# A change to a kernel

A Trainium2 kernel in raw Bass. Each change is traced through the code before it is run; then its result is given, and at the end why.

## The inputs

From the reference program:

~~~python
D_MODEL = 1024
BATCH = 1
SEQ = 512
DEPTH = 1
CHUNK = 64
Q_BLOCK = 128
SB_HEADS = 8
SB_HEAD_DIM = 64
SB_WIDTH = SB_HEADS * SB_HEAD_DIM
HG_HEADS = 4
HG_HEAD_DIM = 128
HG_WIDTH = HG_HEADS * HG_HEAD_DIM
N_BRANCH = 2
D_FF = 4 * D_MODEL
IN_COLS = 3 * SB_WIDTH + 4 * HG_WIDTH + N_BRANCH * D_MODEL
EPS = 1e-6
DEPTH_2 = 2
GRID_W = 64
CTX_LEN = 256
N_MIXERS = 2
N_A = (DEPTH_2 + 1) // 2
N_B = DEPTH_2 // 2
MLA_HEADS = 8
QK_NOPE = 128
QK_ROPE = 64
V_DIM = 128
QK_DIM = QK_NOPE + QK_ROPE
Q_LORA = 384
KV_LORA = 256
ROPE_THETA = 10000.0
GM_CHUNK = 128
GM_GROUPS = 8
GM_HALF = 2 * D_MODEL
GM_GROUP_DIM = GM_HALF // GM_GROUPS
FFN_HIDDEN = 4 * D_MODEL
N_MOD = 6
_drawn_inputs = setup_inputs
def setup_inputs(seed=0):
    out = dict(first_inputs(seed))
    for name, value in second_inputs(seed + 1).items():
        if name != "x":
            out[name + "_2"] = value
    return out
def setup_inputs(seed=0):
    import zlib
    import numpy as np
    out = dict(_drawn_inputs(seed))
    spreads = {}
    factors = {'b_gate': 6.064,
     'lb_logits': 2.766,
     'hg_norm_g': 3.349,
     'ctx_2': 4.913,
     'norm_mix_g_2': 3.259,
     'mla_q_a_norm_2': 8.0,
     'mla_kv_a_norm_2': 8.0,
     'mla_q_norm_2': 8.0,
     'mla_k_norm_2': 8.0,
     'gm_ln_g_2': 5.454,
     'gm_ln_b_2': 24.207,
     'gm_bs_2': 5.698,
     'norm_ffn_g_2': 4.561}
    for name, (base, spread) in spreads.items():
        noise = np.random.default_rng([zlib.crc32(name.encode()), seed]).standard_normal(out[name].shape)
        drawn = base * np.exp(spread * noise) if base else spread * noise
        out[name] = __import__('jax').numpy.asarray(drawn.astype(out[name].dtype))
    for name, factor in factors.items():
        out[name] = (out[name] * factor).astype(out[name].dtype)
    return out
~~~

## The kernel

This version passes the check below. Parts that the changes do not touch are left out, as marked.

~~~python
from contextlib import ExitStack
import concourse.bass as bass
from concourse import mybir
P = 128
T = 512
TC = 256
TK = T + TC
KT = 8
NC4 = T // P
SB_HEADS = 8
HG_HEADS = 4
MLA_HEADS = 8
EPS = 1e-6
D_MODEL = 1024
UNIT = 1024
W_SLOTS = 4
RAW_SLOTS = 4
CHUNK_UNITS = 2
HGRN_LEVELS = (64, 32, 16, 8, 4, 2, 1)
ADA_CHUNKS = 28
# ... lines 21 to 33 left out
FIRST = {}
_at = 0
for _name, _n in STREAM:
    FIRST[_name] = _at
# ... lines 38 to 48 left out
N_VECS = _at
# ... lines 50 to 54 left out
N_CONST_A = _at
# ... lines 56 to 59 left out
N_CONST_B = _at
def build_program(nc, weights, ada, x_t, ctx_t, vecs_in, const_a, const_b, ident_in, ws_t, bs_in, out):
    ctx = ExitStack()
    with ctx:
        KB = 1024
        a0 = (nc.sbuf_base + 31) // 32 * 32
        def at(name, off, cols, dt=F32):
            return nc.alloc_sbuf_tensor_at(name, [P, cols], dt, offset=a0 + off)
# ... lines 68 to 70 left out
        XH0, HH0, HL0, H0 = 64 * KB, 96 * KB, 112 * KB, 128 * KB
        M0 = 144 * KB
        x_hi = at("x_hi", XH0, KT * T, F32R)
        x_lo = at("x_lo", XH0 + 16 * KB, KT * T, F32R)
# ... lines 75 to 82 stand in the diff
        ones = at("ones", S0, P)
        ident = at("ident", S0 + 512, P)
        neg_ones = at("neg_ones", S0 + 1024, P)
        vecs = at("vecs", S0 + 1536, N_VECS)
        mods = at("mods", S0 + 1536 + 4 * N_VECS + 12, 4 * ADA_CHUNKS)
        derived = at("derived", S0 + 1536 + 4 * N_VECS + 12 + 448, 120)
        cst_a = at("cst_a", M0, N_CONST_A)
# ... lines 90 to 108 left out
        ada_w = at("ada_w", M0, 2 * 4096)
# ... lines 110 to 112 left out
        cst_b = at("cst_b", M0, N_CONST_B)
# ... lines 114 to 119 left out
        ctxx = at("ctxx", M0 + 36 * KB, KT * TC)
# ... lines 121 to 123 left out
        kpe_sq = at("kpe_sq", M0 + 32 * KB, TK)
        q_sq = at("q_sq", M0 + 36 * KB, 3 * T)
        q_rp = at("q_rp", M0 + 42 * KB, 2 * T)
        k_sq = at("k_sq", M0 + 46 * KB, TK)
        k_r = at("k_r", M0 + 49 * KB, TK)
        q_tmp = at("q_tmp", HH0 + 24 * KB, T)
        c_hi = at("c_hi", HH0, KT * TC, F32R)
        c_lo = at("c_lo", HH0 + 8 * KB, KT * TC, F32R)
        qn = at("qn", XH0, MLA_HEADS * T)
        qr = at("qr", XH0 + 16 * KB, 4 * T)
        kr_a = at("kr_a", XH0 + 24 * KB, 2 * TK)
        kn = at("kn", HH0, MLA_HEADS * TK)
# ... lines 136 to 141 left out
        wst = at("wst", M0 + 32 * KB, KT * P)
        rs_b = at("rs_b", M0 + 36 * KB, KT * P)
        bs_b = at("bs_b", M0 + 40 * KB, KT * P)
        extra = at("extra", M0 + 44 * KB, 16 * P)
        g_u = at("g_u", M0 + 52 * KB, T)
# ... lines 147 to 159 stand in the diff
               "off_score", "off_kept", "ho_out", "ho_sq", "ho_total", "ho_log", "ho_scale", "ho_norm",
               "hg_sig", "hg_gate", "ho_high", "ho_low"]
# ... lines 162 to 171 left out
        sem = {n: ctx.enter_context(nc.semaphore(n)) for n in names}
        def v(name, j=0, n=1):
            o = VECS[name][0] + j
            return vecs[:, o:o + n]
        def tile(t, j, w=T):
            return t[:, j * w:(j + 1) * w]
        D_C, D_CC, D_LB, D_OLB, D_GAIN, D_RQ, D_AT = 0, 8, 16, 20, 24, 64, 96
        def dcol(o, n=1):
            return derived[:, o:o + n]
        def mod_col(layer, part, j):
            fb = part * KT + j
            chunk = fb // 4
            return (layer * 2 + chunk // 6) * 4 * ADA_PER_IT + (chunk % 6) * 4 + fb % 4
# ... lines 185 to 187 left out
        def mcol(c):
            return mods[:, c:c + 1]
# ... lines 190 to 194 left out
        def firsts(table):
            n, found = 0, {}
            for name, k in table:
                found[name] = n
                n += k
            found["end"] = n
# ... lines 201 to 227 stand in the diff
                for s in range(RAW_SLOTS):
                    sp.wait_ge(sem["w_ready"], r * 8 - 8 + 2 * s + 2)
                    load_chunk(r * RAW_SLOTS + s, s)
            for c in range(rounds * RAW_SLOTS, n_chunks):
                sp.wait_ge(sem["w_ready"], 2 * (c - RAW_SLOTS) + 2)
                load_chunk(c, c % RAW_SLOTS)
        @block.gpsimd
        def _(pool):
            def split_unit(u, k, first=False):
                if k % 2 == 0:
                    slot = k // 2
                    pool.wait_ge(sem["raw_in%d" % slot], (u - k) * 2 + 16)
                src = raw[:, k * UNIT:(k + 1) * UNIT]
# ... lines 241 to 257 left out
        def _(pe):
# ... lines 259 to 264 left out
            def group(dst, u, parts, first=True, last=True, new_unit=True, each=None, ready=None):
                if new_unit:
                    start_unit(u, ready)
                n = len(parts)
                for i, (j, hi, lo) in enumerate(parts):
                    if each is not None:
                        each(i)
                    m = pe.matmul(dst, w(w_hi, u, j), lo, start=first and i == 0, stop=False)
                    if new_unit and i == 0:
                        m.then_inc(sem["unit_started"], 1)
                    pe.matmul(dst, w(w_hi, u, j), hi, start=False, stop=False)
                    m = pe.matmul(dst, w(w_lo, u, j), hi, start=False, stop=last and i == n - 1)
                return m
            def a_bank(n):
                wait_pos(pe, "a_free", n - 3)
                return ps[:, n % 4, :]
            def d_bank(n):
                wait_pos(pe, "d_free", n - 1)
                return ps[:, 4 + n % 2, :]
            def x_parts(hi=x_hi, lo=x_lo, k=KT, w_=T, first_tile=0):
                return [(first_tile + j, tile(hi, j, w_), tile(lo, j, w_)) for j in range(k)]
            def stat(name, w_=T):
                i = NI[name]
# ... lines 288 to 298 stand in the diff
                    pe.wait_ge(sem["n_done"], NT[name] + i + 1)
                return each
# ... lines 301 to 326 left out
                                m.then_inc(sem["a_full"], 1)
            pe.wait_ge(sem["ones_set"], 2)
# ... lines 329 to 341 left out
                    pe.wait_ge(sem["a_free"], A["hg_f"])
# ... lines 343 to 375 left out
            def cst(name, j=0, n=P):
                if name == "neg_one":
# ... lines 378 to 383 stand in the diff
                    sb_scores(h + 1)
# ... lines 385 to 387 left out
            for j in range(4):
                group(a_bank(A["hg_f"] + j), FIRST["hg_f"] + j, x_parts()).then_inc(sem["a_full"], 1)
# ... lines 390 to 392 left out
            pe.wait_ge(sem["a_free"], A["merge"])
            pe.wait_ge(sem["d_free"], D["hg_g"])
# ... lines 395 to 402 left out
                        pe.wait_ge(sem["d_free"], D["hg_q"] + 4)
# ... lines 404 to 470 left out
            def feed_forward(name, norm, n_ff, with_ada):
                u0, a0_, d0_ = FIRST[name], A[name], D[name]
                with pe.Fori(0, 4) as it:
                    for j in range(8):
                        n = a0_ + it * 8 + j
                        pe.wait_ge(sem["a_free"], n - 3)
                        parts = x_parts()
                        group(ps[:, (a0_ + j) % 4, :], u0 + j, parts, ready=u0 + it * 16 + j,
                              each=norm_waits(norm) if j == 0 else None).then_inc(sem["a_full"], 1)
                    for j in range(8):
                        n = d0_ + it * 8 + j
                        pe.wait_ge(sem["d_free"], n - 1)
                        def hidden(i):
                            pe.wait_ge(sem["f_low"], it * 8 + n_ff * 32 + i + 1)
                        group(ps[:, 4 + (d0_ + j) % 2, :], u0 + 8 + j, x_parts(h_hi, h_lo),
                              ready=u0 + it * 16 + 8 + j, each=hidden if j == 0 else None)\
                            .then_inc(sem["d_full"], 1)
                    if with_ada:
                        pe.wait_ge(sem["ada_step"], it * 8 * ADA_PER_IT + 8 * ADA_PER_IT)
                        pe.wait_ge(sem["bank7_free"], it + 1)
                        for c in range(4 * ADA_PER_IT):
                            m = pe.matmul(ps[:, 7, c:c + 1], ada_acc[:, c * P:(c + 1) * P], ones[:, 0:1],
                                          start=True, stop=True)
                        m.then_inc(sem["ada_cols"], 1)
# ... lines 495 to 515 stand in the diff
                m = None
                for k in range(3):
                    t = 3 * b + k
                    u = FIRST["q_b"] + t // 8
                    if b == 0:
                        pe.wait_ge(sem["n_done"], NT["cq"] + k + 1)
# ... lines 522 to 527 stand in the diff
                        own = cst_b[:, CONSTS["half"][0] + hh:CONSTS["half"][0] + hh + 1]
# ... lines 529 to 548 left out
                        pe.wait_ge(sem["n_done"], NT["ck"] + 2)
                    group(dst, FIRST["k_b"] + h // 4, parts, new_unit=(h % 4 == 0 and half == 0))\
                        .then_inc(sem["a_full"], 1)
                pe.wait_ge(sem["a_free"], A["k_b"] + 2 * h + 2)
# ... lines 553 to 580 left out
                    m.then_inc(sem["a_full"], 1)
# ... lines 582 to 587 left out
                    pe.wait_ge(sem["a_free"], A["ff1"])
# ... lines 589 to 630 left out
            for j in range(KT):
                group(d_bank(D["mla_o"] + j), FIRST["mla_o"] + j, x_parts(o_hi, o_lo),
                      each=attended if j == 0 else None).then_inc(sem["d_full"], 1)
            pe.wait_ge(sem["o_low"], MLA_HEADS)
            stat("ffn0")
# ... lines 636 to 647 stand in the diff
                pe.wait_ge(sem["n_done"], NT["mix1"] + k + 1)
            token_major(FIRST["gm_v"], A["gm_v"], 4)
            for half in range(2):
                for j in range(8):
                    f = half * 8 + j
# ... lines 653 to 658 stand in the diff
                                      gv[:, c * 2048 + f * P:c * 2048 + (f + 1) * P],
                                      wst[:, (f // 2) * P:(f // 2 + 1) * P], start=True, stop=True)
                    m.then_inc(sem["d_full"], 1)
                def mixed(i, half=half):
                    pe.wait_ge(sem["gu_low"], half * 8 + i + 1)
# ... lines 664 to 673 stand in the diff
            xs = (lambda j: tile(x_hi, j), lambda j: tile(x_lo, j))
            gain = lambda n: (lambda j: dcol(D_GAIN + 8 * n + j))
# ... lines 676 to 683 stand in the diff
                       (lambda j: tile(cq_hi, j), lambda j: tile(cq_lo, j))),
                "ck": (lambda j: tile(ck_raw, j, TK), TK, 256, lambda j: v("kv_a_norm", j), None,
                       (lambda j: tile(ck_hi, j, TK), lambda j: tile(ck_lo, j, TK))),
                "ffn0": (main, T, 1024, gain(2), lambda j: mcol(mod_col(0, 3, j)), xs),
# ... lines 688 to 695 stand in the diff
            return ps[:, b:b + 2, :].rearrange("p b t -> p (b t)")
# ... lines 697 to 702 left out
        def _(act):
            def ordered(s, value):
                act.wait_ge(sem[s], value)
            def copy(out_, in_):
# ... lines 707 to 726 stand in the diff
                pieces = [(6, 0, min(w_, T))] + ([(7, T, w_)] if w_ > T else [])
                for bank, lo_, hi_ in pieces:
                    m = act.activation(n_r[:, lo_:hi_], ps[:, bank, 0:hi_ - lo_], ACT.Ln, bias=EPS,
# ... lines 730 to 738 stand in the diff
                    if shift is None:
                        m = copy(dst[0](j), t)
                    else:
                        m = act.activation(dst[0](j), t, ACT.Identity, bias=shift(j))
                    m.then_inc(sem["n_high"], 1)
            def a_tile(n):
                act.wait_ge(sem["a_full"], n + 1)
# ... lines 746 to 749 left out
            def copy_out(n, dst, scale=None):
# ... lines 751 to 753 left out
                else:
# ... lines 755 to 761 stand in the diff
                copy_out(A["sb_qk"] + 4 + j, tile(sb_k, j))
# ... lines 763 to 770 left out
                m.then_inc(sem["act_order"], 1)
                ordered("act_order", 2 * h + 1)
                act.activation(sb_e[:, :], sb_e[:, :], ACT.Exp, scale=-1.0).then_inc(sem["act_order"], 1)
# ... lines 774 to 797 left out
            act.activation(dcol(D_OLB, 4), dcol(D_LB, 4), ACT.Sigmoid, scale=-1.0).then_inc(sem["act_order"], 1)
# ... lines 799 to 805 left out
                act.activation(tile(hg_k, j), t, ACT.Sigmoid, scale=-1.0).then_inc(sem["a_free"], 1)
# ... lines 807 to 813 left out
                act.wait_ge(sem["d_free"], D["hg_q"] + j + 1)
# ... lines 815 to 835 left out
            act.dma_start(hres[:, :], x_t).then_inc(sem["x_loaded"], 16)
# ... lines 837 to 844 left out
                    act.wait_ge(sem["d_free"], D["hg_g"] + j - 1)
# ... lines 846 to 848 left out
            for j in range(KT):
                for g, name in enumerate(("gate_a", "gate_b")):
# ... lines 851 to 854 left out
                    if j >= 2:
                        act.wait_ge(sem["d_free"], D["merge"] + 2 * (j - 2) + g + 1)
                    act.activation(tile(m_t, (j % 2) * 2 + g), t, ACT.Sigmoid, bias=v(name, j))\
                        .then_inc(sem["a_free"], 1)
# ... lines 859 to 876 stand in the diff
                        act.activation(tile(f_r, j % 2), ps[:, (a0_ + j) % 4, :], ACT.Relu)\
                            .then_inc(sem["a_free"], 1)
                        act.wait_ge(sem["a_free"], n + a0_ + 1)
                        act.wait_ge(sem["d_full"], it * 8 + d0_)
                        act.activation(tile(h_hi, j), tile(f_r, j % 2), ACT.Square).then_inc(sem["f_high"], 1)
                    if with_ada:
# ... lines 883 to 896 stand in the diff
            for j in range(3):
                n = A["kv_a"] + 2 * j
# ... lines 899 to 908 stand in the diff
                t = a_tile(A["q_b"] + b)
# ... lines 910 to 918 left out
                act.activation(tile(q_sq, w_in), t, ACT.Square).then_inc(sem["a_free"], 1)
# ... lines 920 to 928 left out
                    act.activation(k_sq[:, lo_:hi_], t, ACT.Square).then_inc(sem["a_free"], 1)
# ... lines 930 to 934 left out
                    .then_inc(sem["act_order"], 1)
# ... lines 936 to 946 left out
            def at_exp(s):
# ... lines 948 to 952 left out
                act.activation(tile(at_p, s % 2, TK), ps_pair(b)[:, 0:TK], ACT.Exp,
                               bias=dcol(D_AT + 4 * (s % 2) + 1), scale=dcol(D_RQ + s),
                               accum_out=dcol(D_AT + 4 * (s % 2) + 2)).then_inc(sem["s_exp"], 1)
            def at_copy(s):
# ... lines 957 to 959 left out
                for half in range(2):
                    act.wait_ge(sem["t_full"], 2 * s + half + 1)
                    dst = at_pt[:, half * 3 * T:(half + 1) * 3 * T].rearrange("p (k t) -> p k t", k=3)
                    src = ps[:, 4 + half, 0:3 * P].rearrange("p (k t) -> p k t", k=3)
# ... lines 964 to 968 left out
            for s in range(4 * MLA_HEADS):
# ... lines 970 to 972 left out
                if s % 4 == 1 and s > 4:
# ... lines 974 to 984 stand in the diff
                    n = A["gm_v"] + cb * 4 + c
                    act.activation(gv[:, c * 2048 + cb * T:c * 2048 + (cb + 1) * T], a_tile(n), ACT.Gelu)\
                        .then_inc(sem["a_free"], 1)
# ... lines 988 to 990 left out
            act.activation(var, var, ACT.Ln, bias=EPS).then_inc(sem["gv_log"], 1)
            ordered("gv_log", 1)
            act.activation(var, var, ACT.Exp, scale=-0.5).then_inc(sem["gv_rstd"], 1)
            for half in range(2):
                for j in range(8):
                    f = half * 8 + j
                    t = a_tile(A["gm_u"] + f)
# ... lines 998 to 1001 left out
                    act.activation(g_u[:, :], t, ACT.Gelu).then_inc(sem["a_free"], 1)
                    act.wait_ge(sem["gu_mul"], f + 1)
# ... lines 1004 to 1010 stand in the diff
                act.dma_start(out[:, j * T:(j + 1) * T], tile(hres, j)).then_inc(sem["stored"], 16)
            act.wait_ge(sem["stored"], 16 * KT)
        @block.vector
        def _(dve):
            class Order:
                n = 0
            def ordered(ins):
# ... lines 1018 to 1043 stand in the diff
                    if j + 1 < k:
                        scaled(j + 1)
                    dve.wait_ge(sem["n_high"], NH[name] + j + 1)
                    high = dst[0](j).bitcast(F32)
                    if shift is None:
                        m = dve.tensor_tensor(dst[1](j), norm_t(name, j), high, ALU.subtract)
                    else:
# ... lines 1051 to 1056 stand in the diff
            dve.memset(ones[:, :], 1.0).then_inc(sem["ones_set"], 1)
            dve.memset(neg_ones[:, :], -1.0).then_inc(sem["ones_set"], 1)
# ... lines 1059 to 1065 stand in the diff
                    dve.wait_ge(sem["sp_decay"], h - 1)
                o = (h % 2) * 1280
# ... lines 1068 to 1098 left out
                dve.wait_ge(sem["a_free"], A["hg_f"] + j + 1)
# ... lines 1100 to 1104 left out
                    .then_inc(sem["d_free"], 1)
# ... lines 1106 to 1161 left out
                    .then_inc(sem["d_free"], 1)
                dve.wait_ge(sem["d_free"], D["hg_g"] + j + 1)
# ... lines 1164 to 1167 left out
            for j in range(KT):
                for g in range(2):
                    n = 2 * j + g
                    dve.wait_ge(sem["a_free"], A["merge"] + n + 1)
# ... lines 1172 to 1175 left out
                        .then_inc(sem["d_free"], 1)
                dve.wait_ge(sem["d_free"], D["merge"] + 2 * j + 2)
                dve.tensor_tensor(tile(m_t, 4), tile(m_t, 4), tile(m_t, 5), ALU.add).then_inc(sem["mg_sum"], 1)
# ... lines 1179 to 1181 left out
            def add_out(n, j, gate, bank=None):
                dve.wait_ge(sem["d_full"], n + 1)
# ... lines 1184 to 1196 stand in the diff
                        r, part = divmod(slot_no - 1, 2)
                        cvec = D_CC if r == 6 else D_C
                        acc = tile(ada_acc, r)
                        if part == 0:
                            dve.wait_ge(sem["ada_in%d" % (r % 2)], it * (64 if r % 2 == 0 else 48) + 16 * (r // 2) + 16)
                            if r == 0:
                                dve.wait_ge(sem["bank7_free"], it + 1)
# ... lines 1204 to 1213 left out
                            dve.sem_inc(sem["ada_used"], 1)
                    for j in range(8):
                        n = it * 8 + j
                        dve.wait_ge(sem["a_free"], n + a0_ + 1)
                        dve.tensor_tensor(tile(f_s, j % 2), tile(f_r, j % 2), tile(f_r, j % 2), ALU.mult)\
                            .then_inc(sem["f_square"], 1)
                        dve.wait_ge(sem["f_square"], n + n_ff * 32 + 3)
                        dve.wait_ge(sem["f_high"], n + n_ff * 32 + 1)
# ... lines 1222 to 1224 left out
                    for j in range(8):
# ... lines 1226 to 1237 stand in the diff
                                              ("ffn0", lambda j: mod_col(0, 4, j)), ("mix1", lambda j: mod_col(1, 1, j)),
                                              ("ffn1", lambda j: mod_col(1, 4, j)))):
# ... lines 1240 to 1257 stand in the diff
                if pr:
# ... lines 1259 to 1261 left out
                dve.tensor_tensor(tile(qr, pr), tile(qr, pr), q_tmp[:, :], ALU.add).then_inc(sem["qb_rope"], 1)
# ... lines 1263 to 1298 left out
                    o_low_of(s // 4 - 1)
# ... lines 1300 to 1312 stand in the diff
                dve.scalar_tensor_tensor(extra[:, f * P:(f + 1) * P], rs_b[:, g * P:(g + 1) * P], v("ln_b", f),
                                         bs_b[:, g * P:(g + 1) * P], ALU.mult, ALU.add)\
                    .then_inc(sem["gm_extra"], 1)
            dve.wait_ge(sem["a_free"], A["gm_u"])
# ... lines 1317 to 1330 left out
            for half in range(2):
                for j in range(8):
# ... lines 1333 to 1336 left out
                    src = ps[:, 4 + n % 2, :].rearrange("p (c t) -> p c t", c=NC4)
# ... lines 1338 to 1340 left out
                                             ALU.mult, ALU.add).then_inc(sem["d_free"], 1)
                    dve.wait_ge(sem["d_free"], n + 1)
                    dve.wait_ge(sem["a_free"], A["gm_u"] + f + 1)
# ... lines 1344 to 1346 left out
                    dve.tensor_tensor(g_s[:, :], g_t[:, :], g_u[:, :], ALU.mult).then_inc(sem["gu_mul"], 1)
                    dve.wait_ge(sem["gu_high"], f + 1)
                    dve.tensor_tensor(tile(h_lo, j), g_s[:, :], tile(h_hi, j).bitcast(F32), ALU.subtract)\
# ... lines 1350 to 1357 stand in the diff
def _pack(tiles):
# ... lines 1359 to 1416 left out
    chunks, bias = [], []
    for it in range(4):
# ... lines 1419 to 1453 left out
        for half in (0, 32):
# ... lines 1455 to 1465 left out
    half = np.stack([np.arange(P) < 64, np.arange(P) >= 64], 1)
    b = np.concatenate([rot, np.cos(ang), np.sin(ang), half], 1).astype(np.float32)
    return np.ascontiguousarray(a), np.ascontiguousarray(b), np.eye(P, dtype=np.float32)
def _arrays(inputs):
    import numpy as np
    ada, ada_bias = _ada(inputs)
    ca, cb, ident = _constants()
# ... lines 1473 to 1493 left out
~~~

## The check

Each version is built for the chip and then run in the instruction-level simulator with its race detector on. The run must end, and the outputs must be finite and agree with the reference within bounds. A version can fail by a data race, a semaphore race, a deadlock, NaN or inf, wrong values, a read of memory that it has not written, or a refusal by the build. The simulator fills memory that was never written with NaN and refuses most reads of bytes that still belong to an earlier tile.

## Change 1, to the kernel above

~~~diff
--- before.py
+++ after.py
@@ -75,8 +75,13 @@
         h_hi = at("h_hi", HH0, KT * T, F32R)
         h_lo = at("h_lo", HL0, KT * T, F32R)
         hres = at("hres", H0, KT * T)
-        n_sq = at("n_sq", HL0, 2 * TK)
-        n_acc = at("n_acc", HL0 + 6 * KB, TK)
+        n_sq = at("n_sq", M0 + 54 * KB, 2 * T)
+        n_acc = at("n_acc", M0 + 58 * KB, T)
+        l_sq = at("l_sq", HL0, 2 * TK)
+        l_acc = at("l_acc", HL0 + 6 * KB, TK)
+        g_sq = at("g_sq", M0 + 46 * KB, 2 * T)
+        g_acc = at("g_acc", M0 + 50 * KB, T)
+        g_x = at("g_x", HL0, 2 * T)
         n_r = at("n_r", HL0 + 9 * KB, TK)
         n_t = at("n_t", HL0 + 12 * KB, 2 * T)
         S0 = M0 + 60 * KB
@@ -147,13 +152,14 @@
         g_t = at("g_t", M0 + 54 * KB, T)
         g_s = at("g_s", M0 + 56 * KB, T)
         g_st = at("g_st", M0 + 58 * KB, 64)
-        bs_row = at("bs_row", M0 + 52 * KB, KT * P)
+        bs_row = at("bs_row", M0, KT * P)
         ps = ctx.enter_context(nc.psum_tensor("ps", [P, 8, T], F32))
         names = (
-            ["raw_in%d" % i for i in range(RAW_SLOTS)]
+            ["raw_in%d" % i for i in range(RAW_SLOTS)] + ["x_in%d" % i for i in range(4)]
             + ["split_turn", "w_high", "w_ready", "unit_started", "a_full", "a_free", "d_full", "d_free"]
-            + ["x_loaded", "small_loaded", "ones_set", "act_order", "dve_order"]
+            + ["x_loaded", "vecs_loaded", "small_loaded", "ones_set", "act_order", "dve_order"]
             + ["n_squared", "n_added", "n_total", "n_log", "n_scale", "n_scaled", "n_high", "n_done"]
+            + ["g_squared", "g_added", "g_inverse", "g_sum", "g_log", "g_scale", "final_done"]
             + ["sp_scores", "sp_log", "sp_soft", "sp_decay", "sp_weights", "sp_out", "sp_high", "sp_low"]
             + ["hp_zero", "lb_diff", "lb_ready", "silu_c", "silu_done", "hf_sig", "hf_f", "hf_k", "hf_qs", "hf_log", "hf_b"]
             + ["lv_diff", "lv_exp", "lv_pair", "lv_score", "lv_kept", "off_diff", "off_exp", "ho_ready",
@@ -201,27 +207,31 @@
             return found
         A = firsts(A_TILES)
         D = firsts(D_TILES)
-        NORMS = [("norm1", 8), ("norm2", 8), ("final", 8), ("mix0", 8), ("ctx", 8), ("cq", 3), ("ck", 2),
+        NORMS = [("norm1", 8), ("norm2", 8), ("final", 8), ("ctx", 8), ("cq", 3), ("ck", 2),
                  ("ffn0", 8), ("mix1", 8), ("ffn1", 8)]
         NSQ = firsts([(n, k - 1) for n, k in NORMS])
         NT = firsts(NORMS)
         NI = {n: i for i, (n, _) in enumerate(NORMS)}
+        def squares_at(name):
+            return (l_sq, l_acc) if name in ("cq", "ck") else (n_sq, n_acc)
         def wait_pos(eng, s, value):
             if not isinstance(value, int) or value > 0:
                 eng.wait_ge(sem[s], value)
         block = ctx.enter_context(nc.Block())
         @block.sync
         def _(sp):
-            sp.dma_start(hres[:, :], x_t).then_inc(sem["x_loaded"], 16)
+            for i in range(4):
+                sp.dma_start(hres[:, 2 * i * T:2 * (i + 1) * T], x_t[:, 2 * i * T:2 * (i + 1) * T])\
+                    .then_inc(sem["x_in%d" % i], 16)
             def load_chunk(c, slot):
                 sp.dma_start(raw[:, slot * 2 * UNIT:(slot + 1) * 2 * UNIT], weights[c, :, :])\
                     .then_inc(sem["raw_in%d" % slot], 16)
-            load_chunk(0, 0)
-            sp.dma_start(vecs[:, :], vecs_in).then_inc(sem["small_loaded"], 16)
-            sp.dma_start(ident[:, :], ident_in).then_inc(sem["small_loaded"], 16)
-            sp.dma_start(cst_a[:, :], const_a).then_inc(sem["small_loaded"], 16)
-            for c in range(1, RAW_SLOTS):
+            sp.dma_start(vecs[:, :], vecs_in).then_inc(sem["vecs_loaded"], 16)
+            for c in range(RAW_SLOTS):
                 load_chunk(c, c)
+                if c == 1:
+                    sp.dma_start(ident[:, :], ident_in).then_inc(sem["small_loaded"], 16)
+                    sp.dma_start(cst_a[:, :], const_a).then_inc(sem["small_loaded"], 16)
             n_chunks = (N_UNITS + 1) // CHUNK_UNITS
             rounds = n_chunks // RAW_SLOTS
             with sp.Fori(1, rounds) as r:
@@ -288,11 +298,14 @@
                 pe.wait_ge(sem["n_added"], NSQ[name] + dict(NORMS)[name] - 1)
                 if i:
                     pe.wait_ge(sem["n_scale"], i)
+                acc = squares_at(name)[1]
+                m = pe.matmul(ps[:, 6, 0:min(w_, T)], ones[:, :], acc[:, 0:min(w_, T)], start=True, stop=True)
                 if w_ > T:
-                    pe.matmul(ps[:, 6, :], ones[:, :], n_acc[:, 0:T], start=True, stop=True)
-                    m = pe.matmul(ps[:, 7, 0:w_ - T], ones[:, :], n_acc[:, T:w_], start=True, stop=True)
-                else:
-                    m = pe.matmul(ps[:, 6, 0:w_], ones[:, :], n_acc[:, 0:w_], start=True, stop=True)
+                    m = pe.matmul(ps[:, 7, 0:w_ - T], ones[:, :], acc[:, T:w_], start=True, stop=True)
+                if name == "final":
+                    pe.wait_ge(sem["bank7_free"], 5)
+                    pe.wait_ge(sem["g_added"], KT - 1)
+                    m = pe.matmul(ps[:, 7, :], ones[:, :], g_acc[:, :], start=True, stop=True)
                 m.then_inc(sem["n_total"], 1)
             def norm_waits(name):
                 def each(i):
@@ -378,6 +391,7 @@
                     return neg_ones[:, :]
                 o = CONSTS[name][0] + j
                 return cst_a[:, o:o + n]
+            pe.wait_ge(sem["small_loaded"], 32)
             sb_scores(0)
             for h in range(SB_HEADS):
                 if h + 1 < SB_HEADS:
@@ -495,21 +509,20 @@
             stat("norm2")
             feed_forward("ff0", "norm2", 0, True)
             stat("final")
-            stat("mix0")
+            for j in range(3):
+                group(a_bank(A["q_a"] + j), FIRST["q_a"] + j, x_parts(), each=norm_waits("final") if j == 0 else None)\
+                    .then_inc(sem["a_full"], 1)
             stat("ctx", TC)
-            for j in range(3):
-                group(a_bank(A["q_a"] + j), FIRST["q_a"] + j, x_parts(), each=norm_waits("mix0") if j == 0 else None)\
-                    .then_inc(sem["a_full"], 1)
             for j in range(3):
                 n = A["kv_a"] + 2 * j
                 group(a_bank(n), FIRST["kv_a"] + j, x_parts()).then_inc(sem["a_full"], 1)
                 group(a_bank(n + 1)[:, 0:TC], FIRST["kv_a"] + j, x_parts(c_hi, c_lo, w_=TC), new_unit=False,
                       each=norm_waits("ctx") if j == 0 else None).then_inc(sem["a_full"], 1)
+                if j == 0:
+                    stat("cq")
             pe.wait_ge(sem["kpe_scaled"], 1)
             pe.wait_ge(sem["cstb_loaded"], 16)
             pe.matmul(ps[:, 4, :], cst_b[:, 0:P], kpe[:, TC:TK], start=True, stop=True).then_inc(sem["kpe_rot"], 1)
-            stat("cq")
-            stat("ck", TK)
             for b in range(12):
                 pr, w_in = b // 3, b % 3
                 dst = a_bank(A["q_b"] + b)
@@ -522,6 +535,8 @@
                     m = group(dst, u, [(t % 8, tile(cq_hi, k), tile(cq_lo, k))], first=k == 0, last=k == 2,
                               new_unit=t % 8 == 0)
                 m.then_inc(sem["a_full"], 1)
+                if b == 2:
+                    stat("ck", TK)
                 if w_in == 2:
                     pe.wait_ge(sem["a_free"], A["q_b"] + 3 * pr + 3)
                     for hh in range(2):
@@ -636,12 +651,12 @@
             feed_forward("ff1", "ffn0", 1, False)
             stat("mix1")
             pe.wait_ge(sem["gm_loaded"], 32)
+            pe.wait_ge(sem["d_free"], D["gm_u"])
             for i in range(2):
-                pe.wait_ge(sem["n_scale"], NI["mix1"] + 1)
-                pe.matmul(ps[:, 6 + i, :], ones[:, :], wst[:, i * T:(i + 1) * T], start=True, stop=True)\
+                pe.matmul(ps[:, 4 + i, :], ones[:, :], wst[:, i * T:(i + 1) * T], start=True, stop=True)\
                     .then_inc(sem["gm_rows"], 1)
+            pe.wait_ge(sem["n_scale"], NI["mix1"] + 1)
             for i in range(2):
-                pe.wait_ge(sem["gm_copy"], i + 1)
                 pe.matmul(ps[:, 6 + i, :], ones[0:1, :], bs_row[0:1, i * T:(i + 1) * T], start=True, stop=True)\
                     .then_inc(sem["gm_rows"], 1)
             for k in range(KT):
@@ -653,6 +668,7 @@
                     group(a_bank(A["gm_u"] + f), FIRST["gm_u"] + half * 16 + j, x_parts()).then_inc(sem["a_full"], 1)
                     dst = d_bank(D["gm_u"] + half * 16 + j)
                     if f == 0:
+                        pe.wait_ge(sem["gm_copy"], 4)
                         pe.wait_ge(sem["gv_norm"], 4)
                     for c in range(NC4):
                         m = pe.matmul(dst[:, c * P:(c + 1) * P],
@@ -664,10 +680,9 @@
                 for j in range(8):
                     group(d_bank(D["gm_u"] + half * 16 + 8 + j), FIRST["gm_u"] + half * 16 + 8 + j,
                           x_parts(h_hi, h_lo), each=mixed if j == 0 else None).then_inc(sem["d_full"], 1)
-            pe.wait_ge(sem["gm_copy"], 4)
             stat("ffn1")
             feed_forward("ff2", "ffn1", 2, False)
-        NH = firsts([(n, 0 if n == "final" else k) for n, k in NORMS])
+        NH = NT
         NK = dict(NORMS)
         def norm_spec(name):
             main = lambda j: tile(hres, j)
@@ -676,8 +691,7 @@
             return {
                 "norm1": (main, T, 1024, lambda j: v("norm1", j), None, xs),
                 "norm2": (main, T, 1024, lambda j: v("norm2", j), None, xs),
-                "final": (main, T, 1024, lambda j: v("final", j), None, None),
-                "mix0": (main, T, 1024, gain(0), lambda j: mcol(mod_col(0, 0, j)), xs),
+                "final": (main, T, 1024, gain(0), lambda j: mcol(mod_col(0, 0, j)), xs),
                 "ctx": (lambda j: tile(ctxx, j, TC), TC, 1024, gain(1), lambda j: mcol(ctx_col(0, j)),
                         (lambda j: tile(c_hi, j, TC), lambda j: tile(c_lo, j, TC))),
                 "cq": (lambda j: tile(cq_raw, j), T, 384, lambda j: v("q_a_norm", j), None,
@@ -688,8 +702,12 @@
                 "mix1": (main, T, 1024, gain(3), lambda j: mcol(mod_col(1, 0, j)), xs),
                 "ffn1": (main, T, 1024, gain(4), lambda j: mcol(mod_col(1, 3, j)), xs),
             }[name]
+        def square_of(name, j):
+            squares, w_ = squares_at(name)[0], norm_spec(name)[1]
+            step = TK if squares is l_sq else T
+            return squares[:, ((j - 1) % 2) * step:((j - 1) % 2) * step + w_]
         def norm_t(name, j):
-            return tile(n_sq, j % 2, TK) if name == "ck" else n_t[:, (j % 2) * T:(j % 2) * T + norm_spec(name)[1]]
+            return tile(l_sq, j % 2, TK) if name == "ck" else n_t[:, (j % 2) * T:(j % 2) * T + norm_spec(name)[1]]
         seg = [0, 512, 896, 1152]
         AX_X = mybir.AxisListType.X
         def ps_pair(b):
@@ -707,20 +725,37 @@
                 return act.activation(out_, in_, ACT.Copy)
             def exp_tables():
                 act.preload_act_table_set("natural_log_exp_and_others")
+            def load_ada(chunk, slot):
+                act.dma_start(tile(ada_w, slot, 4096), ada[bass.ds(chunk, 1), :, :].rearrange("a p n -> (a p) n"))\
+                    .then_inc(sem["ada_in%d" % slot], 16)
             def norm(name, ready):
                 src, w_, feats, _, shift, dst = norm_spec(name)
                 i, k = NI[name], NK[name]
+                squares, acc = squares_at(name)
                 for j in range(k):
                     ready(j)
                     if j == 0:
                         if i:
                             act.wait_ge(sem["n_total"], i)
-                        buf = n_acc[:, 0:w_]
+                        buf = acc[:, 0:w_]
                     else:
                         if j >= 3:
                             act.wait_ge(sem["n_added"], NSQ[name] + j - 2)
-                        buf = n_sq[:, ((j - 1) % 2) * TK:((j - 1) % 2) * TK + w_]
+                        buf = square_of(name, j)
                     act.activation(buf, src(j), ACT.Square).then_inc(sem["n_squared"], 1)
+                    if name == "final":
+                        if j >= 3:
+                            act.wait_ge(sem["g_added"], j - 2)
+                        act.activation(tile(g_sq, (j - 1) % 2) if j else g_acc[:, :], src(j), ACT.Square,
+                                       scale=v("final", j)).then_inc(sem["g_squared"], 1)
+                if name == "norm2":
+                    for chunk in range(2):
+                        load_ada(chunk, chunk)
+                if name == "final":
+                    act.wait_ge(sem["ada_used"], ADA_CHUNKS + 1)
+                    act.dma_start(cst_b[:, :], const_b).then_inc(sem["cstb_loaded"], 16)
+                    act.wait_ge(sem["ada_cols"], 4)
+                    act.dma_start(ctxx[:, :], ctx_t).then_inc(sem["ctx_loaded"], 16)
                 act.wait_ge(sem["n_total"], i + 1)
                 if i:
                     act.wait_ge(sem["n_done"], NT[name])
@@ -730,9 +765,17 @@
                                        scale=1.0 / feats)
                 m.then_inc(sem["n_log"], 1)
                 ordered("n_log", i + 1)
+                if name == "final":
+                    act.activation(g_x[:, 0:T], n_r[:, 0:w_], ACT.Exp, scale=-1.0).then_inc(sem["g_inverse"], 1)
+                    ordered("g_inverse", 1)
                 act.activation(n_r[:, 0:w_], n_r[:, 0:w_], ACT.Exp, scale=-0.5).then_inc(sem["n_scale"], 1)
-                if dst is None:
-                    return
+                if name == "final":
+                    act.wait_ge(sem["g_sum"], 1)
+                    act.activation(g_x[:, T:2 * T], g_x[:, 0:T], ACT.Ln, bias=EPS, scale=1.0 / feats)\
+                        .then_inc(sem["g_log"], 1)
+                    ordered("g_log", 1)
+                    act.activation(g_x[:, T:2 * T], g_x[:, T:2 * T], ACT.Exp, scale=-0.5)\
+                        .then_inc(sem["g_scale"], 1)
                 for j in range(k):
                     act.wait_ge(sem["n_scaled"], NH[name] + j + 1)
                     t = norm_t(name, j)
@@ -755,7 +798,7 @@
                     m = act.activation(dst, t, ACT.Copy, scale=scale)
                 m.then_inc(sem["a_free"], 1)
             exp_tables()
-            norm("norm1", lambda j: (act.wait_ge(sem["x_loaded"], 16), act.wait_ge(sem["small_loaded"], 48)))
+            norm("norm1", lambda j: act.wait_ge(sem["x_in%d" % (j // 2)], 16))
             for j in range(4):
                 copy_out(A["sb_qk"] + j, tile(sb_q, j), scale=0.125)
             for j in range(4):
@@ -859,18 +902,14 @@
                 act.wait_ge(sem["mg_sum"], j + 1)
                 copy(tile(m_hi, j), tile(m_t, 4)).then_inc(sem["mg_high"], 1)
             exp_tables()
-            def load_ada(chunk, slot):
-                act.dma_start(tile(ada_w, slot, 4096), ada[bass.ds(chunk, 1), :, :].rearrange("a p n -> (a p) n"))\
-                    .then_inc(sem["ada_in%d" % slot], 16)
             def feed_forward(name, n_ff, with_ada):
                 a0_, d0_ = A[name], D[name]
-                with act.Fori(0, 4) as it:
+                def groups(it, last):
                     for j in range(8):
-                        if with_ada:
-                            r = 0 if j == 0 else (j + 1) // 2 if j % 2 else None
-                            if r is not None:
-                                act.wait_ge(sem["ada_used"], it * 7 + max(r - 2, -1) + 2)
-                                load_ada(it * 7 + r, r % 2)
+                        if with_ada and j in (3, 5, 7):
+                            r = (j + 1) // 2
+                            act.wait_ge(sem["ada_used"], it * 7 + r)
+                            load_ada(it * 7 + r, r % 2)
                         n = it * 8 + j
                         act.wait_ge(sem["a_full"], n + a0_ + 1)
                         act.wait_ge(sem["f_square"], n + n_ff * 32 + 1)
@@ -883,14 +922,16 @@
                         for r in (5, 6):
                             act.wait_ge(sem["ada_used"], it * 7 + r)
                             load_ada(it * 7 + r, r % 2)
+                        if not last:
+                            for r in (1, 0):
+                                act.wait_ge(sem["ada_used"], it * 7 + 8 - r)
+                                load_ada(it * 7 + 7 + r, r)
+                with act.Fori(0, 3) as it:
+                    groups(it, False)
+                groups(3, True)
             norm("norm2", lambda j: act.wait_ge(sem["d_free"], D["w_out"] + j + 1))
             feed_forward("ff0", 0, True)
-            act.wait_ge(sem["ada_used"], ADA_CHUNKS + 1)
-            act.dma_start(cst_b[:, :], const_b).then_inc(sem["cstb_loaded"], 16)
-            act.wait_ge(sem["ada_cols"], 4)
-            act.dma_start(ctxx[:, :], ctx_t).then_inc(sem["ctx_loaded"], 16)
-            norm("final", lambda j: act.wait_ge(sem["d_free"], D["mla_o"]))
-            norm("mix0", lambda j: act.wait_ge(sem["n_done"], NT["final"] + j + 1))
+            norm("final", lambda j: act.wait_ge(sem["d_free"], D["mla_o"] - 8 + j + 1))
             norm("ctx", lambda j: act.wait_ge(sem["ctx_loaded"], 16))
             for j in range(3):
                 copy_out(A["q_a"] + j, tile(cq_raw, j))
@@ -899,10 +940,11 @@
                 dst = kpe_raw if j == 2 else ck_raw[:, j * TK:(j + 1) * TK]
                 copy(dst[:, TC:TK], a_tile(n)).then_inc(sem["a_free"], 1)
                 copy(dst[:, 0:TC], a_tile(n + 1)[:, 0:TC]).then_inc(sem["a_free"], 1)
+                if j == 0:
+                    norm("cq", lambda j: None)
             ordered("a_free", A["q_b"])
             act.activation(kpe[:, :], kpe_raw[:, :], ACT.Copy, scale=v("k_rope")).then_inc(sem["kpe_scaled"], 1)
             act.activation(kpe_sq[:, :], kpe_raw[:, :], ACT.Square).then_inc(sem["kpe_squared"], 1)
-            norm("cq", lambda j: None)
             norm("ck", lambda j: None)
             for b in range(12):
                 pr, w_in = b // 3, b % 3
@@ -974,11 +1016,10 @@
                     o_high_of(s // 4 - 1)
             o_high_of(MLA_HEADS - 1)
             norm("ffn0", lambda j: act.wait_ge(sem["d_free"], D["mla_o"] + j + 1))
-            feed_forward("ff1", 1, False)
-            act.wait_ge(sem["d_free"], D["gm_u"])
             act.dma_start(wst[:, :], ws_t).then_inc(sem["gm_loaded"], 16)
             act.dma_start(bs_row[0:1, :], bs_in).then_inc(sem["gm_loaded"], 16)
-            norm("mix1", lambda j: None)
+            feed_forward("ff1", 1, False)
+            norm("mix1", lambda j: act.wait_ge(sem["d_free"], D["gm_u"] - 8 + j + 1))
             act.preload_act_table(ACT.Gelu)
             for cb in range(4):
                 for c in range(NC4):
@@ -1004,7 +1045,7 @@
                     act.wait_ge(sem["d_full"], D["gm_u"] + half * 16)
                     copy(tile(h_hi, j), g_s[:, :]).then_inc(sem["gu_high"], 1)
             exp_tables()
-            norm("ffn1", lambda j: act.wait_ge(sem["d_free"], D["ff2"]))
+            norm("ffn1", lambda j: act.wait_ge(sem["d_free"], D["ff2"] - 8 + j + 1))
             feed_forward("ff2", 2, False)
             for j in range(KT):
                 act.wait_ge(sem["d_free"], D["end"] - 8 + j + 1)
@@ -1018,26 +1059,36 @@
                 Order.n += 1
                 ins.then_inc(sem["dve_order"], 1)
                 dve.wait_ge(sem["dve_order"], Order.n)
-            def norm(name):
+            def add_square(name, j):
+                w_ = norm_spec(name)[1]
+                acc = squares_at(name)[1][:, 0:w_]
+                dve.wait_ge(sem["n_squared"], NT[name] + j + 1)
+                if j > 1:
+                    dve.wait_ge(sem["n_added"], NSQ[name] + j - 1)
+                dve.tensor_tensor(acc, acc, square_of(name, j), ALU.add).then_inc(sem["n_added"], 1)
+                if name == "final":
+                    dve.wait_ge(sem["g_squared"], j + 1)
+                    if j > 1:
+                        dve.wait_ge(sem["g_added"], j - 1)
+                    dve.tensor_tensor(g_acc[:, :], g_acc[:, :], tile(g_sq, (j - 1) % 2), ALU.add)\
+                        .then_inc(sem["g_added"], 1)
+            def norm(name, added=0):
                 src, w_, _, gain, shift, dst = norm_spec(name)
                 i, k = NI[name], NK[name]
-                for j in range(1, k):
-                    dve.wait_ge(sem["n_squared"], NT[name] + j + 1)
-                    if j > 1:
-                        dve.wait_ge(sem["n_added"], NSQ[name] + j - 1)
-                    sq = n_sq[:, ((j - 1) % 2) * TK:((j - 1) % 2) * TK + w_]
-                    dve.tensor_tensor(n_acc[:, 0:w_], n_acc[:, 0:w_], sq, ALU.add).then_inc(sem["n_added"], 1)
+                for j in range(added + 1, k):
+                    add_square(name, j)
                 dve.wait_ge(sem["n_scale"], i + 1)
-                if dst is None:
-                    for j in range(k):
-                        dve.scalar_tensor_tensor(src(j), src(j), gain(j), n_r[:, 0:w_], ALU.mult, ALU.mult)\
-                            .then_inc(sem["n_done"], 1)
-                    return
+                scale = n_r[:, 0:w_]
+                if name == "final":
+                    dve.tensor_tensor(g_x[:, 0:T], ps[:, 7, :], g_x[:, 0:T], ALU.mult).then_inc(sem["g_sum"], 1)
+                    dve.wait_ge(sem["g_scale"], 1)
+                    scale = g_x[:, T:2 * T]
+                    ordered(dve.tensor_tensor(scale, scale, n_r[:, :][:, 0:T], ALU.mult))
                 def scaled(j):
                     if j >= 2:
                         dve.wait_ge(sem["n_high"], NH[name] + j - 1)
                         dve.wait_ge(sem["n_done"], NT[name] + j - 1)
-                    dve.scalar_tensor_tensor(norm_t(name, j), src(j), gain(j), n_r[:, 0:w_], ALU.mult, ALU.mult)\
+                    dve.scalar_tensor_tensor(norm_t(name, j), src(j), gain(j), scale, ALU.mult, ALU.mult)\
                         .then_inc(sem["n_scaled"], 1)
                 scaled(0)
                 for j in range(k):
@@ -1051,6 +1102,10 @@
                         m = dve.scalar_tensor_tensor(dst[1](j), norm_t(name, j), shift(j), high, ALU.add,
                                                      ALU.subtract)
                     m.then_inc(sem["n_done"], 1)
+                if name == "final":
+                    for j in range(KT):
+                        dve.scalar_tensor_tensor(src(j), src(j), v("final", j), n_r[:, 0:T], ALU.mult, ALU.mult)\
+                            .then_inc(sem["final_done"], 1)
             def d_tile(n):
                 dve.wait_ge(sem["d_full"], n + 1)
                 return ps[:, 4 + n % 2, :]
@@ -1059,7 +1114,9 @@
             dve.sem_inc(sem["f_square"], 2)
             dve.sem_inc(sem["ada_used"], 1)
             dve.sem_inc(sem["bank7_free"], 1)
+            dve.wait_ge(sem["vecs_loaded"], 16)
             norm("norm1")
+            dve.wait_ge(sem["small_loaded"], 32)
             def soft(h):
                 dve.wait_ge(sem["sp_log"], h + 1)
                 if h >= 2:
@@ -1184,13 +1241,15 @@
                 src = ps[:, bank if bank is not None else 4 + n % 2, :]
                 dve.scalar_tensor_tensor(tile(hres, j), src, gate, tile(hres, j), ALU.mult, ALU.add)\
                     .then_inc(sem["d_free"], 1)
-            dve.wait_ge(sem["x_loaded"], 32)
+            dve.wait_ge(sem["x_loaded"], 16)
             for j in range(KT):
                 add_out(D["w_out"] + j, j, 1.0)
-            norm("norm2")
-            def feed_forward(name, n_ff, gate, with_ada):
+                if j >= 2:
+                    add_square("norm2", j - 1)
+            norm("norm2", KT - 2)
+            def feed_forward(name, n_ff, gate, with_ada, next_norm):
                 a0_, d0_ = A[name], D[name]
-                with dve.Fori(0, 4) as it:
+                def groups(it, last):
                     def ada_part(slot_no):
                         if not with_ada or not 1 <= slot_no <= 14:
                             return
@@ -1226,12 +1285,17 @@
                         dve.wait_ge(sem["d_full"], it * 8 + d0_ + j + 1)
                         dve.scalar_tensor_tensor(tile(hres, j), ps[:, 4 + (d0_ + j) % 2, :], gate(j), tile(hres, j),
                                                  ALU.mult, ALU.add).then_inc(sem["d_free"], 1)
+                        if last and next_norm is not None and j >= 2:
+                            add_square(next_norm, j - 1)
                         ada_part(8 + j)
                     if with_ada:
                         dve.wait_ge(sem["ada_cols"], it + 1)
                         dve.tensor_copy(mods[:, bass.ds(it * 28, 28)], ps[:, 7, 0:28]).then_inc(sem["bank7_free"], 1)
+                with dve.Fori(0, 3) as it:
+                    groups(it, False)
+                groups(3, True)
             dve.wait_ge(sem["silu_done"], 1)
-            feed_forward("ff0", 0, lambda j: 1.0, True)
+            feed_forward("ff0", 0, lambda j: 1.0, True, "final")
             dve.wait_ge(sem["bank7_free"], 5)
             ordered(dve.tensor_tensor(mods[:, :], mods[:, :], v("ada_b", 0, 4 * ADA_CHUNKS), ALU.add))
             for n, (name, cols) in enumerate((("mix0", lambda j: mod_col(0, 1, j)), ("mix0", lambda j: ctx_col(1, j)),
@@ -1240,18 +1304,19 @@
                 for j in (0, 4):
                     m = dve.scalar_tensor_tensor(dcol(D_GAIN + 8 * n + j, 4), mods[:, cols(j):cols(j) + 4], 1.0,
                                                  v(name, j, 4), ALU.add, ALU.mult)
-            m.then_inc(sem["mod_ready"], 1)
-            norm("final")
+            ordered(m)
+            dve.tensor_tensor(dcol(D_GAIN, 8), dcol(D_GAIN, 8), v("final", 0, 8), ALU.mult)\
+                .then_inc(sem["mod_ready"], 1)
             dve.wait_ge(sem["mod_ready"], 1)
-            norm("mix0")
+            norm("final", KT - 2)
             norm("ctx")
+            norm("cq")
             cos = cst_b[:, P:P + T]
             sin = cst_b[:, P + T:P + 2 * T]
             dve.wait_ge(sem["kpe_rot"], 1)
             dve.tensor_tensor(q_tmp[:, :], ps[:, 4, :], sin, ALU.mult)
             ordered(dve.tensor_tensor(kpe[:, TC:TK], kpe[:, TC:TK], cos, ALU.mult))
             dve.tensor_tensor(kpe[:, TC:TK], kpe[:, TC:TK], q_tmp[:, :], ALU.add).then_inc(sem["kpe_done"], 1)
-            norm("cq")
             norm("ck")
             for pr in range(4):
                 dve.wait_ge(sem["qb_rot"], pr + 1)
@@ -1300,13 +1365,15 @@
             o_low_of(MLA_HEADS - 1)
             for j in range(KT):
                 add_out(D["mla_o"] + j, j, mcol(mod_col(0, 2, j)))
-            norm("ffn0")
-            feed_forward("ff1", 1, lambda j: mcol(mod_col(0, 5, j)), False)
-            norm("mix1")
+                if j >= 2:
+                    add_square("ffn0", j - 1)
+            norm("ffn0", KT - 2)
+            feed_forward("ff1", 1, lambda j: mcol(mod_col(0, 5, j)), False, "mix1")
+            norm("mix1", KT - 2)
             for i in range(4):
                 dve.wait_ge(sem["gm_rows"], i + 1)
                 dst = (rs_b if i < 2 else bs_b)[:, (i % 2) * T:(i % 2 + 1) * T]
-                dve.tensor_copy(dst, ps[:, 6 + i % 2, :]).then_inc(sem["gm_copy"], 1)
+                dve.tensor_copy(dst, ps[:, 4 + i, :]).then_inc(sem["gm_copy"], 1)
             dve.wait_ge(sem["gm_copy"], 4)
             for f in range(16):
                 g = f // 2
@@ -1350,8 +1417,10 @@
                         .then_inc(sem["gu_low"], 1)
                 for j in range(8):
                     add_out(D["gm_u"] + half * 16 + 8 + j, j, mcol(mod_col(1, 2, j)))
-            norm("ffn1")
-            feed_forward("ff2", 2, lambda j: mcol(mod_col(1, 5, j)), False)
+                    if half and j >= 2:
+                        add_square("ffn1", j - 1)
+            norm("ffn1", KT - 2)
+            feed_forward("ff2", 2, lambda j: mcol(mod_col(1, 5, j)), False, None)
 def _units(w, k_tiles, m_tiles):
     t = w.reshape(k_tiles, P, m_tiles, P).transpose(2, 0, 1, 3).reshape(k_tiles * m_tiles, P, P)
     return _pack(t)
~~~

### Trace

1. Hunks in order.
- Buffers: `n_sq`/`n_acc` move to M0+54..60 KB. New `l_sq`/`l_acc` take HL0, `g_sq`/`g_acc` M0+46..52 KB, `g_x` HL0..4 KB. `bs_row` moves to M0.
- Semaphores: `x_in0..3`, `vecs_loaded`, the `g_*` set and `final_done` are added.
- "mix0" leaves NORMS and is folded into "final".
- sync: `x_t` is split over four DMAs; `vecs`, `ident` and `cst_a` are reordered.
- PE: `stat` picks its accumulator, with a second sum into bank 7 for "final". The cq/ck stats move, and the gm rows go to banks 4..7.
- ACT: per-tile ready waits, extra squares for "final", ada loads moved, the ff loop split into Fori(0,3) plus `groups(3, True)`, and the `wst`/`bs_row` DMAs earlier.
- DVE: `add_square` is interleaved into the last ff group and the `add_out` loops; "final" uses a combined scale; `final_done` multiplies are added.

2. Input loading. ACT norm1 waits `x_in%d` at 16 for j//2, and DMA i covers tiles 2i and 2i+1, so each square follows its data. DVE reads the gain column after `vecs_loaded` 16. PE waits `small_loaded` 32 before `sb_scores(0)`, and DVE after norm1, matching two DMAs. ACT's later `vecs` reads follow PE tiles, which follow `n_done`, hence `vecs_loaded`. The later ACT load of `hres` is now the only `x_loaded` increment, and DVE waits 16. Consistent.

3. Buffers. `n_sq` is 2·512·4 = 4096 bytes (54..58 KB) and `n_acc` 2048 (58..60 KB), ending at S0. `g_sq` is 46..50 and `g_acc` 50..52. `ctxx` is 36..44 KB, and `k_sq`/`k_r` (46..52) come later, in ck. Most scratch declared for the first layer and ff is left out, so overlap there cannot be judged.

4. Arithmetic of "final". `n_r` first holds Ln(mean+eps). Exp with scale −1 gives r1², and `ordered("g_inverse", 1)` precedes the in-place Exp that makes r1. Bank 7 holds the sum of (x·g)². Its product with r1², then Ln with 1/1024 and Exp −0.5, gives r2. DVE forms r1·r2, and the gain is (1+scale)·mix0·final. This equals the old two norms in sequence. The gain product follows `ordered(m)`, so the same-engine read after write is covered.

5. Can ACT's ctx Ln overwrite `n_r` while the `final_done` multiplies read it? The wait on `n_done` at NT["ctx"] is met before them. However, ACT also waits `n_total`, which PE raises after `n_added`, and DVE raises that only in adds issued after those multiplies. DVE is strict FIFO by the Trainium skill. The `q_tmp` code likewise lets a later operation's increment cover an earlier operation. Closed by `act.wait_ge(sem["n_total"], i + 1)`.

6. Bank 7 for "final": PE waits `bank7_free` 5 (initial 1 plus four copies), so the `ps[:, 7, 0:28]` reads are done. The DVE read of bank 7 comes after `n_scale`, hence after `n_total`, which sits on the last matmul. Ordered.

7. Next the last ff0 group. DVE's second loop, with `last` true and `next_norm` "final", is: the hres add with `d_free`; then `if last and next_norm is not None and j >= 2: add_square(next_norm, j - 1)`; then `ada_part(8 + j)`. At j=2 the first call is `add_square("final", 1)`, which waits `n_squared` at NT["final"]+2. Who raises that? Only ACT, in `norm("final", ...)`, which stands after `feed_forward("ff0", 0, True)`.

8. Can ACT leave `feed_forward` by then? In `groups(3, True)`, after its j loop, it still runs `for r in (5, 6): act.wait_ge(sem["ada_used"], it * 7 + r)`. For it=3 these need 26 and 27. `ada_used` starts at 1 and rises by one per consumed chunk, so 27 needs 26 chunks: 21 from earlier trips and r=0..4 of this one. That fits the double buffer: r=6 reuses the slot of r=4.

9. When does DVE count r=4? `r, part = divmod(slot_no - 1, 2)`: slot 9 is r=4 part 0, slot 10 is r=4 part 1. The second loop visits slot 8 at j=0, 9 at j=1 and 10 at j=2. The lines just before `dve.sem_inc(sem["ada_used"], 1)` are left out, but it is nested under a condition. The buffer can be freed only after the chunk's second part, and there are two parts per chunk and 14 slots for 7 chunks. On that reading, after j=1 the count is 1+21+4 = 26.

10. At j=2 DVE issues the hres add, then blocks in `add_square` before `ada_part(10)`. ACT passes r=5 at 26 and blocks for r=6 at 27. ACT waits for `ada_used` from DVE, and DVE waits for `n_squared` from ACT. Can PE break this? PE touches neither semaphore. The cycle holds on every schedule.

11. Check of earlier trips: `groups(it, False)` has `last` false, so no `add_square` runs there. The tail loads r=1 and r=0 wait 7·it+7 and 7·it+8, reached at slots 12 and 14 with nothing blocking DVE. The two loads inside norm2 cover trip 0. For r=2 at j=3 the need is 7·it+2, one chunk consumed in the trip, at slot 2. So the first three trips run.

12. Is the cycle present elsewhere? ff1 and ff2 have `with_ada` False, so ACT leaves its groups without such a wait. The `add_out` interleavings run while ACT is already in the norm, or reaches it unaided: at j=2 the square of tile 1 needs only `d_free` from the j=1 add. No cycle.

13. The gm rows: banks 4 and 5 wait `d_free` D["gm_u"], banks 6 and 7 wait mix1's `n_scale`, and the first d-bank write waits `gm_copy` 4. Closed.

14. Ranking. The early parts trace clean where visible, with some scratch overlap undecidable. The ACT/DVE cycle in the last trip of ff0 is certain on every schedule, provided `ada_used` rises in a chunk's second part. The forecast is that the run stops there.

Verdict before the run: it deadlocks (chance of passing: 10 in 100).

### Result

The version deadlocked.

~~~text
DeadlockException: Deadlock detected!
simulate(): machine quiescent with 11 timeline(s) still parked — deadlock:
  Core 0: ACT waits for DVE, DVE waits for ACT.
  The program has branches, so an instruction said to be still to come may never run.
  Core 0: ACT is stuck at I-7533 (DMACopy, kernel.py:729): ada_used (Sem185) is 26 and must be >= 27. DVE I-9803 (EventSemaphore, just before kernel.py:1286) would add 1, but comes 6 instructions after I-9791, where DVE is stuck; 2 more instructions would add to it.
  Core 0: DVE is stuck at I-9791 (TensorTensor, kernel.py:1068): n_squared (Sem122) is 16 and must be >= 18. ACT I-7536 (Activation, kernel.py:745) would add 1, but comes 2 instructions after I-7533, where ACT is stuck; 44 more instructions would add to it.
  Core 0: PE is stuck at I-2861 (RegisterAlu, just before kernel.py:282): d_free (Sem115) is 59 and must be >= 60. DVE I-9805 (TensorScalarPtr, kernel.py:1286) would add 1, but comes 7 instructions after I-9791, where DVE is stuck; 76 more instr
~~~

## Trying a fix

Step 10 found it: ACT's `ada_used` 26 against 27 is the r=6 load, DVE's `n_squared` 16 against 18 is `add_square("final", 1)`. `ada_part(8 + j)` must go first. Moving `norm("cq")` also unguards `cq_raw` reads and `l_acc` against overlapping `q_tmp`; those need waits.

~~~diff
--- before.py
+++ after.py
@@ -942,9 +942,9 @@
                 copy(dst[:, 0:TC], a_tile(n + 1)[:, 0:TC]).then_inc(sem["a_free"], 1)
                 if j == 0:
-                    norm("cq", lambda j: None)
+                    norm("cq", lambda j: act.wait_ge(sem["a_free"], A["q_a"] + j + 1))
             ordered("a_free", A["q_b"])
             act.activation(kpe[:, :], kpe_raw[:, :], ACT.Copy, scale=v("k_rope")).then_inc(sem["kpe_scaled"], 1)
             act.activation(kpe_sq[:, :], kpe_raw[:, :], ACT.Square).then_inc(sem["kpe_squared"], 1)
-            norm("ck", lambda j: None)
+            norm("ck", lambda j: act.wait_ge(sem["kpe_done"], 1))
             for b in range(12):
                 pr, w_in = b // 3, b % 3
@@ -1286,7 +1286,7 @@
                         dve.scalar_tensor_tensor(tile(hres, j), ps[:, 4 + (d0_ + j) % 2, :], gate(j), tile(hres, j),
                                                  ALU.mult, ALU.add).then_inc(sem["d_free"], 1)
+                        ada_part(8 + j)
                         if last and next_norm is not None and j >= 2:
                             add_square(next_norm, j - 1)
-                        ada_part(8 + j)
                     if with_ada:
                         dve.wait_ge(sem["ada_cols"], it + 1)
~~~

Slot 10 now likely raises `ada_used` to 27 before DVE needs a square, so ACT leaves ff0. The `a_free` wait covers earlier ACT copies. The `kpe_done` wait needs only `kpe_rot` and the finished cq norm, so it closes no cycle; it keeps `l_acc`, HH0+22..25 KB, off `q_tmp`, HH0+24..26 KB. Left-out attention scratch at M0+54..60 KB, newly written by `n_sq` and `n_acc`, remains the main risk. Chance of passing: 66 in 100.

The patched version passed the check.

The pass confirms that the deadlock is gone, and likely shows that chunk 4 is counted at slot 10; the patched version was not run on a chip. The reorder cures the fault and keeps the interleaved squares. The `a_free` and `kpe_done` waits were not tested alone. The latter gives up overlapping ACT's ck squares with DVE's kpe rotation; moving `q_tmp` clear of `l_acc` would also mend that place.

## Why change 1 failed

The code decides this: a blocked wait holds back everything behind it on its engine, so two engines must not each wait for an increment that stands behind the other's wait. Before change 1 DVE's ff0 loop held no `add_square`; its adds stood in `norm`, after the loop. A chip would be harmed too: the Trainium skill's page on debugging hangs lists an unsatisfiable set of semaphore waits as a cause of hangs (not run).

The trace in hindsight. Steps 7 to 10 decided it.

Recounted, the numbers of the deciding steps hold, and so do step 11's tail waits 7·it+7 and 7·it+8 at slots 12 and 14.

Step 9 rested on a left-out condition around `dve.sem_inc(sem["ada_used"], 1)`. The printed count, with the next increment still to come after the stuck instruction, bears out that guess. The first result settled nothing about code after ff0, such as steps 4 to 6 and 13. The patched version ran through that code and passed, with two waits added there.

Step 3 left scratch overlap undecided, but it is incomplete on lines that are printed. `q_tmp` at HH0+24 KB is HL0+8..10 KB, and the new `l_acc` is HL0+6..9 KB. In the failing version ACT's first ck square writes `l_acc` with no wait on DVE's use of `q_tmp`. Step 3 also places `k_sq` in ck, but `norm("ck")` does not use it: its square frees an `a_full` tile, later in ACT's code.

No step noticed that change 1 moves ACT's `norm("cq", ...)` ahead of `ordered("a_free", A["q_b"])`, which had put a wait between the copies into `cq_raw` and the squares that read them. The patched version adds a wait at both places. The failing run stopped before either, so no run shows what they would have done without it.

To carry over. When work for a following stage is interleaved into a producer's loop, list what the other engine must still receive from that loop before it can reach the stage, and check that those increments stand ahead of the new wait.
